# A change to a kernel

A Trainium2 kernel in Tile. Each change is traced through the code before it is run; then its result is given, and at the end why.

## The inputs

From the reference program:

~~~python
D_MODEL = 1024
BATCH = 1
SEQ = 512
DEPTH = 2
HEAD_DIM = 64
ROT_DIM = HEAD_DIM // 4
ROPE_THETA = 500000.0
BLOCK_Q = 128
NORM_EPS = 1e-6
D_FF = 2816
DIL_PAIRS = ((128, 1), (512, 4), (2048, 16))
A_GROUPS = len(DIL_PAIRS)
A_SLOTS = 6
B_HEADS = 8
B_KV = 2
B_REP = B_HEADS // B_KV
CMP_BLOCK = 32
CMP_STRIDE = 16
CMP_HIDDEN = 2 * HEAD_DIM
SEL_BLOCK = 64
N_SELECT = 16
WINDOW = 512
FORCE_SCORE = 1e4
C_HEADS = 6
A_WIDTH = A_SLOTS * HEAD_DIM
B_WIDTH = B_HEADS * HEAD_DIM
C_WIDTH = C_HEADS * HEAD_DIM
MIX_WIDTH = A_WIDTH + B_WIDTH + C_WIDTH
A_IN = 3 * A_GROUPS * A_WIDTH
B_Q_IN = B_WIDTH
B_KV_IN = 3 * 2 * B_KV * HEAD_DIM
B_GATE_IN = 3 * B_HEADS
B_IN = B_Q_IN + B_KV_IN + B_GATE_IN
C_IN = 3 * C_WIDTH
IN_WIDTH = A_IN + B_IN + C_IN
kernel_name = 'hybrid_dilated_nsa_stickbreak_macaron'
_drawn_inputs = setup_inputs
def setup_inputs(seed: int = 0) -> dict:
    key = jax.random.key(seed)
    ks = jax.random.split(key, 24)
    def nrm(k, shape, fan_in):
        return jax.random.normal(k, shape, jnp.float32) * (fan_in ** -0.5)
    def gain(k, shape):
        return 1.0 + 0.01 * jax.random.normal(k, shape, jnp.float32)
    L = DEPTH
    x = jax.random.normal(ks[0], (BATCH, SEQ, D_MODEL), jnp.float32)
    offset = jax.random.randint(ks[1], (BATCH, 1), 0, 1024)
    positions = (offset + jnp.arange(SEQ, dtype=jnp.int32)[None, :]).astype(jnp.int32)
    return {
        'x': x,
        'positions': positions,
        'norm_ffn1': gain(ks[2], (L, D_MODEL)),
        'ffn1_w1': nrm(ks[3], (L, D_MODEL, D_FF), D_MODEL),
        'ffn1_w3': nrm(ks[4], (L, D_MODEL, D_FF), D_MODEL),
        'ffn1_w2': nrm(ks[5], (L, D_FF, D_MODEL), D_FF),
        'norm_mix': gain(ks[6], (L, D_MODEL)),
        'w_in': nrm(ks[7], (L, D_MODEL, IN_WIDTH), D_MODEL),
        'cmp_pe_k': 0.1 * jax.random.normal(ks[8], (L, CMP_BLOCK, HEAD_DIM), jnp.float32),
        'cmp_w1_k': nrm(ks[9], (L, CMP_BLOCK * HEAD_DIM, CMP_HIDDEN), CMP_BLOCK * HEAD_DIM),
        'cmp_w2_k': nrm(ks[10], (L, CMP_HIDDEN, HEAD_DIM), CMP_HIDDEN),
        'cmp_pe_v': 0.1 * jax.random.normal(ks[11], (L, CMP_BLOCK, HEAD_DIM), jnp.float32),
        'cmp_w1_v': nrm(ks[12], (L, CMP_BLOCK * HEAD_DIM, CMP_HIDDEN), CMP_BLOCK * HEAD_DIM),
        'cmp_w2_v': nrm(ks[13], (L, CMP_HIDDEN, HEAD_DIM), CMP_HIDDEN),
        'w_gate': nrm(ks[14], (L, D_MODEL, 3 * D_MODEL), D_MODEL),
        'w_up': nrm(ks[15], (L, MIX_WIDTH, D_MODEL), B_WIDTH),
        'w_out': nrm(ks[16], (L, D_MODEL, D_MODEL), D_MODEL),
        'norm_ffn2': gain(ks[17], (L, D_MODEL)),
        'ffn2_w1': nrm(ks[18], (L, D_MODEL, D_FF), D_MODEL),
        'ffn2_w3': nrm(ks[19], (L, D_MODEL, D_FF), D_MODEL),
        'ffn2_w2': nrm(ks[20], (L, D_FF, D_MODEL), D_FF),
        'norm_final': gain(ks[21], (D_MODEL,)),
    }
def setup_inputs(seed=0):
    import zlib
    import numpy as np
    out = dict(_drawn_inputs(seed))
    spreads = {}
    factors = {'norm_ffn1': 8.0,
     'norm_mix': 8.0,
     'cmp_pe_k': 8.0,
     'cmp_pe_v': 14.064,
     'norm_ffn2': 8.0,
     'norm_final': 30.101}
    for name, (base, spread) in spreads.items():
        noise = np.random.default_rng([zlib.crc32(name.encode()), seed]).standard_normal(out[name].shape)
        drawn = base * np.exp(spread * noise) if base else spread * noise
        out[name] = jnp.asarray(drawn.astype(out[name].dtype))
    for name, factor in factors.items():
        out[name] = (out[name] * factor).astype(out[name].dtype)
    return out
~~~

## The kernel

This version passes the check below. Parts that the changes do not touch are left out, as marked.

~~~python
from collections import deque
from contextlib import ExitStack
import concourse.bass as bass
import concourse.tile as tile
from concourse import mybir
from concourse._compat import with_exitstack
F32 = mybir.dt.float32
F32R = mybir.dt.float32r
I32 = mybir.dt.int32
AF = mybir.ActivationFunctionType
ALU = mybir.AluOpType
AX = mybir.AxisListType
S = 512
# ... lines 14 to 20 stand in the diff
EPS = 1e-6
NEG = -1.0e30
INV_FREQ = (1.0, 0.1939227432012558, 0.03760603070259094, 0.007292664609849453, 0.0014142135623842478,
            0.00027424818836152554, 5.3182957344688475e-05, 1.0313385246263351e-05)
MAGIC = 12582912.0
CHUNK = 1024
def _split(v, bits, parts):
    import math
    out = []
    for _ in range(parts - 1):
        if v == 0.0:
            out.append(0.0)
            continue
        e = math.floor(math.log2(abs(v)))
        q = 2.0 ** (e - bits + 1)
        p = math.trunc(v / q) * q
        out.append(p)
        v -= p
    out.append(v)
    return out
class Unit:
    def __init__(self, make, need=None, gap=0.0, tiles=0, pt=False):
        self.make, self.need, self.gap, self.tiles, self.pt = make, need, gap, tiles, pt
        self.t_fin = self.p_fin = not pt
        self.due, self.kind = 0.0, ""
class Trunk:
    def __init__(self, ctx, tc, ins, out):
        self.ctx, self.tc, self.nc, self.ins, self.out = ctx, tc, tc.nc, ins, out
        self.done, self.over, self.obs = set(), set(), {}
# ... lines 50 to 56 left out
        self.wp = pool("wp", bufs=2)
        self.dp = pool("dp", bufs=2, space=bass.MemoryType.DRAM)
        self.acc_p = pool("acc", bufs=4, space=PS)
        self.s_p = pool("sps", bufs=1, space=PS)
        self.t_p = pool("tps", bufs=2, space=PS)
        self.o_p = pool("ops", bufs=1, space=PS)
    def mm(self, out, lhsT, rhs, start, stop, **kw):
        n = 1
        for d in rhs.shape[1:]:
            n *= d
        if rhs.dtype == F32R and n >= 256:
            self.clock += n / 2.4
        else:
            self.clock += max(200.0, 4 * n / 2.4)
        self.nc.tensor.matmul(out, lhsT, rhs, start=start, stop=stop, **kw)
    def acc(self):
        return self.acc_p.tile([128, 512], F32, tag="acc", name="acc")
    def sps(self):
        return self.s_p.tile([128, 512], F32, tag="s", name="sps")
    def tps(self):
        return self.t_p.tile([128, 512], F32, tag="t", name="tps")
    def ops(self):
        return self.o_p.tile([128, 512], F32, tag="o", name="ops")
# ... lines 80 to 95 left out
    def load_x(self, gi):
# ... lines 97 to 100 left out
        for i, nm in enumerate(("norm_ffn1", "norm_mix", "norm_ffn2")):
# ... lines 102 to 113 left out
        self.G = self.ctile([128, 120], F32, "G")
        ps = self.tps()
        self.transpose(ps[:, :120], gr[:120, :])
        nc.vector.tensor_copy(self.G, ps[:, :120])
        self.h, self.gh, self.gl, self.normed = [], [], [], gi
        pss = []
        for k in range(KD):
            ps = (self.acc, self.acc, self.acc, self.acc, self.tps, self.tps, self.sps, self.ops)[k]()
# ... lines 122 to 138 left out
    def after_traced(self):
        st = ExitStack()
        for e in (mybir.EngineType.DVE, mybir.EngineType.Pool, mybir.EngineType.Activation):
            last = next((i for i in reversed(self.nc.cur_bb.bb.instructions) if i.engine == e), None)
            if last is not None:
                st.enter_context(self.tc.issue_after(last))
        return st
    def mix_constants(self):
        nc = self.nc
        ct = self.ctile
        with self.tc.tile_pool(name="cw", bufs=1) as cw:
            def W(name, shape=(128, 64)):
# ... lines 151 to 184 left out
            for m, step in ((a1, 4096.0), (a2, 4096.0 * 1024.0)):
# ... lines 186 to 190 left out
                p3 = _split(phi, 12, 3)
# ... lines 192 to 243 left out
    def stat_add(self, k, h, square=None, stream=False, pin=False):
        nc = self.nc
        first = k == 0
        if first:
            self.ss = self.rp.tile([128, 512], F32, tag="ss", name="ss", bufs=1)
        t = self.ss if first else self.rp.tile([128, 512], F32, tag="hr", name="sq", bufs=2)
        if square:
            i = nc.scalar.activation(t, h, AF.Square)
            if pin:
                self.tc.keep_in_program_order(i)
        else:
            nc.gpsimd.tensor_tensor(t, h, h, op=ALU.mult)
        if not first:
            (nc.vector if stream else nc.gpsimd).tensor_tensor(self.ss, self.ss, t, op=ALU.add)
    def rstd(self, dil=False):
        nc = self.nc
        ps = self.tps()
# ... lines 261 to 266 left out
        ms, r, t, rq = tile_("ms"), tile_("r"), tile_("rt"), tile_("rq")
# ... lines 268 to 270 left out
        nc.vector.tensor_tensor(t, ms, r, op=ALU.mult)
# ... lines 272 to 277 left out
    def rbcast(self):
        nc = self.nc
        ps = self.tps()
# ... lines 281 to 283 left out
        self.Rb = self.rp.tile([128, 512], F32, tag="Rb", name="Rb", bufs=1)
        nc.scalar.activation(self.Rb, ps, AF.Copy)
    def scaled(self, k, src, gi, pin=False):
        nc = self.nc
        g = self.G[:, gi * 8 + k:gi * 8 + k + 1]
        hi = self.gp.tile([128, 512], F32R, tag="gh", name="gh")
        lo = self.gp.tile([128, 512], F32R, tag="gl", name="gl")
        i = nc.scalar.activation(hi, src, AF.Copy, scale=g)
        if pin:
            self.tc.keep_in_program_order(i)
        nc.vector.scalar_tensor_tensor(lo, src, g, hi.bitcast(F32), op0=ALU.mult, op1=ALU.subtract)
        self.gh.append(hi)
        self.gl.append(lo)
    def norm(self, gi):
        if self.normed == gi:
            return
        self.normed, self.gh, self.gl = gi, [], []
        for k in range(KD):
            self.scaled(k, self.h[k], gi)
    def wsplit(self, srcs, nk, n):
        nc = self.nc
        m = nk * n
        raw = self.wp.tile([128, CHUNK], F32, tag="raw", name="raw", bufs=3)
        v = raw[:, :m].rearrange("p (k c) -> p k c", k=nk)
        for c0, cn, src in srcs:
            nc.sync.dma_start(v[:, :, c0:c0 + cn], src.rearrange("(k p) c -> p k c", p=128))
        his, los = [], []
        kk = CHUNK // 2 // n
        for k in range(0, nk, kk):
            x = v[:, k:min(k + kk, nk)]
            hi, lo = self.wtiles(x.shape[1], n)
            nc.scalar.activation(hi, x, AF.Copy)
            nc.vector.tensor_tensor(lo, x, hi.bitcast(F32), op=ALU.subtract)
# ... lines 317 to 319 left out
    def wtiles(self, k, n):
        return [self.wp.tile([128, CHUNK // 2], F32R, tag=t, name=t, bufs=4)[:, :k * n]
                .rearrange("p (k c) -> p k c", k=k) for t in ("whi", "wlo")]
    def wload(self, src, nk, n):
        raw = self.wp.tile([128, CHUNK], F32, tag="raw", name="raw", bufs=3)
        v = raw[:, :nk * n].rearrange("p (k c) -> p k c", k=nk)
        self.nc.sync.dma_start(v, src.rearrange("(k p) c -> p k c", p=128))
        return v
    def start_stream(self, *queues):
        self.queues = [[iter(q), None] for q in queues]
        self.nsplit = 0
        self.job = self.cur = self.run = self.rest = None
        self.fetch()
    def fetch(self):
        self.cur = None
        e = self.job and next(self.job, None)
        if not e:
            self.job = None
            for q in self.queues:
                if q[1] is None:
                    q[1] = next(q[0], None)
                if q[1] and (q[1][0] is None or q[1][0]()):
# ... lines 342 to 347 left out
    def later(self, n=99):
        while n and self.rest:
            if next(self.rest, 1):
                self.rest = None
            n -= 1
    def step(self):
        if self.run is None:
            if self.cur is None:
                self.fetch()
                if self.cur is None:
                    return False
            use, w, n = self.cur
            self.fetch()
            self.later(n)
            self.run = use(*w)
# ... lines 363 to 365 left out
    def until(self, cond):
        while not cond():
            if not self.step():
                raise RuntimeError("the stream of weights is stuck")
    def weave(self, units):
# ... lines 371 to 378 left out
        def resume(u):
            r = next(u.gen, None)
            if r is None:
                act.remove(u)
            else:
                u.kind, u.due = r[0], self.clock + r[1]
        while pend or act:
            u = next((u for i, u in enumerate(act) if u.due <= self.clock and may(i)), None)
            if u is not None:
                resume(u)
                continue
            p = pend[0] if pend and len(act) < 7 and (pend[0].need is None or pend[0].need()) and (
                sum(a.tiles for a in act) + pend[0].tiles <= 6) else None
            if p is not None and self.clock >= launch:
                pend.popleft()
                p.gen = p.make(p)
                act.append(p)
                launch = self.clock + p.gap
                resume(p)
                continue
            if self.step():
                continue
            times = [u.due for i, u in enumerate(act) if may(i)] + ([launch] if p is not None else [])
# ... lines 402 to 408 stand in the diff
            for ci, kn in enumerate(kcuts):
                def use(hi, lo, k0=k0, kn=kn, ci=ci):
# ... lines 411 to 417 stand in the diff
                            cs = slice(j * 128, (j + 1) * 128)
                            for k in range(kj, min(kj + 2, kn)):
                                g = k0 + k
                                self.mm(p, hi[k][:, cs], xh[g], start=(g == 0), stop=False)
                                self.mm(p, hi[k][:, cs], xl[g], start=False, stop=False)
                                self.mm(p, lo[k][:, cs], xh[g], start=False, stop=(g == nk - 1))
                                if each and g == nk - 1:
                                    each(j, p)
                                if k < kn - 1 or j == 0:
                                    yield 0
                    if ci < len(after) and after[ci]:
                        after[ci]()
                    if post and k0 + kn == nk:
                        post(ps)
                    yield 1
# ... lines 433 to 454 stand in the diff
            st["fp"] = st["cm"].__enter__()
        def finished():
# ... lines 457 to 747 stand in the diff
        n = sum(w for _, w in cols)
        ps = []
        tok = (lambda t, j: t.rearrange("p (m c) -> p c m", c=4)[:, j, :]) if dil else (
            lambda t, j: t[:, j * 128:(j + 1) * 128])
        def entries():
            for ci, k0 in enumerate(range(0, KD, kn)):
                srcs, o = [], 0
                for c, w in cols:
                    srcs.append((o, w, W[k0 * 128:(k0 + kn) * 128, c:c + w]))
                    o += w
                def use(hi, lo, k0=k0, ci=ci):
                    if k0 == 0:
                        if pre:
                            pre()
                        ps.extend(self.acc() for _ in range(4))
                    for j in range(4):
                        p = ps[j][:, :n]
                        for k in range(kn):
                            g = k0 + k
                            xh, xl = tok(self.gh[g], j), tok(self.gl[g], j)
                            self.mm(p, xh, hi[k], start=(g == 0), stop=False)
                            self.mm(p, xl, hi[k], start=False, stop=False)
                            self.mm(p, xh, lo[k], start=False, stop=(g == KD - 1))
                            if k < kn - 1:
                                yield 0
                        if k0 + kn == KD:
                            evac(j, ps[j])
                        if j < 3:
                            yield 0
                    if ci < len(after) and after[ci]:
                        after[ci]()
                    if k0 + kn == KD and post:
                        post()
                    yield 1
                yield srcs, kn, n, use
        return ready, entries()
    def rope(self, x, dil, H):
        nc = self.nc
        c0 = 4 if dil else 0
        shp = [128, 4, H, 16]
        cos = self.cos[:, c0:c0 + 4, None, :].to_broadcast(shp)
        sin = self.sin[:, c0:c0 + 4, None, :].to_broadcast(shp)
        ta, tb = self.et("ra"), self.et("rb")
        a = ta[:, :64 * H].rearrange("p (t h d) -> p t h d", t=4, h=H)
        b = tb[:, :64 * H].rearrange("p (t h d) -> p t h d", t=4, h=H)
# ... lines 793 to 795 left out
        nc.gpsimd.tensor_tensor(x[:, :, :, 0:8], a[:, :, :, 0:8], b[:, :, :, 8:16], op=ALU.subtract)
        nc.gpsimd.tensor_tensor(x[:, :, :, 8:16], a[:, :, :, 8:16], b[:, :, :, 0:8], op=ALU.add)
    def st(self, dt, name):
        return self.mp.tile([128, 512], dt, tag="st", name=name, bufs=12)
    def trans4(self, view):
        ps = self.tps()
# ... lines 802 to 804 left out
    def q_stacks(self, view):
        nc = self.nc
        ps = self.trans4(view)
        out = []
        for h in range(2):
            t = self.st(F32R, "qs")
            own = slice(64 * h, 64 * h + 64)
            oth = slice(64 - 64 * h, 128 - 64 * h)
            nc.scalar.activation(t[own], ps[own], AF.Copy)
            nc.vector.tensor_tensor(t[oth], ps[own], t[own].bitcast(F32), op=ALU.subtract)
            out.append(t)
        return out
    def k_dup(self, view):
        nc = self.nc
        ps = self.trans4(view)
        hi, lo = self.st(F32R, "kh"), self.st(F32R, "kl")
        nc.scalar.activation(hi, ps, AF.Copy)
        nc.vector.tensor_tensor(lo, ps, hi.bitcast(F32), op=ALU.subtract)
        return hi, lo
    def scores(self, ps, q, k, i, n):
        self.mm(ps, q[:, i * 128:(i + 1) * 128], k[0][:, :n], start=True, stop=False)
        self.mm(ps, q[:, i * 128:(i + 1) * 128], k[1][:, :n], start=False, stop=True)
    def v_split(self, V2, j, ps, heads, r):
        nc = self.nc
        src = ps.rearrange("p (h d) -> p h d", d=64)
        hi, lo = V2[:, j, :heads, 0:64], V2[:, j, :heads, 64:128]
        nc.scalar.activation(hi, src, AF.Copy, scale=r)
        nc.vector.scalar_tensor_tensor(lo, src, r, hi.bitcast(F32), op0=ALU.mult, op1=ALU.subtract)
    def attend(self, U, u, q, k, chain, V2, h, O, new, first, last, end):
        nc = self.nc
        es = []
        if u == 0:
            ps, e = self.sps(), self.et("e")
# ... lines 838 to 842 left out
        else:
            for i in (2, 3):
                n = 128 * (i + 1)
                ps, e = self.sps(), self.et("e")
# ... lines 847 to 854 left out
        for b in range(0, len(blocks), 2):
            T = self.tps()
# ... lines 857 to 864 left out
            else:
                c0 = 0
# ... lines 867 to 873 left out
        U.t_fin = True
# ... lines 875 to 886 left out
        U.p_fin = True
# ... lines 888 to 895 left out
        hi = self.mp.tile([128, 512], F32R, tag="oh", name="oh", bufs=5)
        lo = self.mp.tile([128, 512], F32R, tag="ol", name="ol", bufs=5)
        nc.scalar.activation(hi, src, AF.Copy)
        nc.vector.tensor_tensor(lo, src, hi.bitcast(F32), op=ALU.subtract)
        return hi, lo
    def c_inputs(self, l, p):
        nc = self.nc
        c = self.cin[p] = {}
        def pre():
# ... lines 905 to 909 left out
        def evac(j, ps):
            r, rq = self.r[:, j:j + 1], self.rq[:, j:j + 1]
            nc.scalar.activation(c["nq"][:, j, :], ps[:, 0:128], AF.Copy, scale=rq)
            nc.scalar.activation(
                c["nk"][:, j, :].rearrange("p (h r d) -> p h r d", h=2, r=2),
                ps[:, 128:256].rearrange("p (h d) -> p h d", h=2)[:, :, None, :].to_broadcast([128, 2, 2, 64]),
                AF.Copy, scale=r)
            self.v_split(c["v"], j, ps[:, 256:384], 2, r)
        return self.project_in(l, [(C_IN0 + t * 384 + p * 128, 128) for t in range(3)], 2, False, evac, pre,
                               lambda: self.done.add(("c", l, p)),
                               after=(None, None, lambda: self.rstd(True), self.rbcast) if p == 0 else ())
# ... lines 921 to 933 left out
    def c_unit(self, l, p, h, u):
# ... lines 935 to 945 left out
        def make(U):
            c = self.cin[p]
            def first(O):
# ... lines 949 to 951 left out
            def end(O):
                if u == 1:
                    if h == 0:
                        c["of"] = self.mp.tile([128, 512], F32, tag="of", name="of", bufs=1)
                    self.head_out(O["t"], h, c["of"])
                    O["free"] = self.clock + 2500
                    if h == 1:
                        self.oc.append(self.o_split(c["of"]))
                        self.done.add(("co", l, p))
                        if p == 2:
                            self.done.add(("cdone", l))
# ... lines 963 to 967 left out
    def gate(self, l, mx, mq, out, ready=None, keep=None):
        nc = self.nc
        def post(ps):
            for j, p in enumerate(ps):
                t = out(j)
                nc.vector.tensor_tensor(t, p, self.Rb, op=ALU.mult)
                nc.scalar.activation(t, t, AF.Tanh, scale=0.5)
                if keep:
                    keep(j, t)
        return self.proj(self.ins["w_gate"][l], 0, (4, 4), mx * D + mq * 256, lambda: (self.gh, self.gl), post,
                         ready=ready)
    def up(self, l, r0, mq, o, post, ready=None, load=None):
# ... lines 980 to 987 left out
        for mq in range(4):
            yield self.gate(l, 2, mq, lambda j, mq=mq: out(j, mq),
                            lambda mq=mq: (("mixing", l) if mq < 4 else ("co", l, 1) if mq < 2 else ("cmp", l)) in self.done)
    def up_first(self, l, o, ready):
        nc = self.nc
        for mq in range(4):
            def post(ps, mq=mq):
                for j in range(2):
                    y = self.y[2 * mq + j]
                    nc.vector.scalar_tensor_tensor(y, y, 1.0, ps[j], op0=ALU.add, op1=ALU.mult)
# ... lines 998 to 1002 left out
        for mq in range(n):
# ... lines 1004 to 1008 left out
    def merge(self, l, mx, r0, o, ready):
        nc = self.nc
        for mq in range(4):
# ... lines 1012 to 1015 left out
            def load(mq=mq, ts=ts):
                for j in range(2):
                    nc.sync.dma_start(out(j, ts), self.gates[mx, mq][:, j, :])
            def post(ps, mq=mq, ts=ts):
                for j in range(2):
                    y = self.y[2 * mq + j]
                    nc.vector.scalar_tensor_tensor(ts[j], ts[j], 1.0, ps[j], op0=ALU.add, op1=ALU.mult)
                    (nc.gpsimd if mx else nc.vector).tensor_tensor(y, y, ts[j], op=ALU.add)
                if mq == 3:
                    self.done.add(("merge", l, mx))
# ... lines 1026 to 1030 left out
    def project_out(self, l):
        nc = self.nc
        yh, yl, h = [], [], []
        def pre():
            for k in range(KD):
                hi = self.gp.tile([128, 512], F32R, tag="gh", name="yh")
                lo = self.gp.tile([128, 512], F32R, tag="gl", name="yl")
# ... lines 1038 to 1041 left out
        for mq in range(4):
            def post(ps, mq=mq):
                for j in range(2):
                    m = 2 * mq + j
                    t = self.rp.tile([128, 512], F32, tag="hr", name="hr", bufs=2)
                    nc.sync.dma_start(t, self.spill[:, m, :])
                    hn = self.hp.tile([128, 512], F32, tag="h", name="h")
                    nc.vector.scalar_tensor_tensor(hn, ps[j], 0.5, t, op0=ALU.mult, op1=ALU.add)
                    h.append(hn)
                    self.stat_add(m, hn)
                if mq == 3:
                    self.h = h
                    self.done.add(("out", l))
            yield self.proj(self.ins["w_out"][l], 0, (4, 4), mq * 256, lambda: (yh, yl), post,
                            pre=pre if mq == 0 else None,
                            ready=lambda: ("merge", l, 0) in self.done and ("merge", l, 1) in self.done)
    def b_inputs(self, l):
# ... lines 1059 to 1062 left out
        def evac_q(j, ps):
            for p in range(4):
                nc.scalar.activation(b["q"][p][:, j, :], ps[:, p * 128:(p + 1) * 128], AF.Copy,
                                     scale=self.rq[:, j:j + 1])
        yield self.project_in(l, [(B_IN0, 512)], 2, False, evac_q, pre_q)
        b["v"], b["k"], b["nk"] = [], [None, None], []
        for br in range(2):
            def pre(br=br):
                if br == 0:
                    b["v"] = [self.mp.tile([128, 4, 2, 128], F32R, tag="v2", name="vb", bufs=3) for _ in range(2)]
                    b["natc"] = self.mp.tile([128, 4, 256], F32, tag="nat", name="natc", bufs=2)
                    b["gl"] = self.mp.tile([128, 4, 24], F32, tag="gl", name="glog", bufs=1)
                b["nk"].append(self.mp.tile([128, 4, 2, 2, 64], F32, tag="nat", name="natk", bufs=2))
            def evac(j, ps, br=br):
                r = self.r[:, j:j + 1]
                if br == 0:
                    nc.scalar.activation(b["natc"][:, j, :], ps[:, 0:256], AF.Copy, scale=r)
                    ps = ps[:, 256:512]
                else:
                    nc.vector.tensor_scalar(b["gl"][:, j, :], ps[:, 256:280], r, None, op0=ALU.mult)
                nc.scalar.activation(b["nk"][br][:, j], ps[:, 0:128].rearrange("p (g d) -> p g d", g=2)[:, :, None, :]
                                     .to_broadcast([128, 2, 2, 64]), AF.Copy, scale=r)
                self.v_split(b["v"][br], j, ps[:, 128:256], 2, r)
            def post(br=br):
                if br == 1:
                    glf = b["gl"].rearrange("p t n -> p (t n)")
                    nc.scalar.activation(glf, glf, AF.Tanh, scale=0.5)
                    nc.vector.tensor_scalar(glf, glf, 0.5, 0.5, op0=ALU.mult, op1=ALU.add)
                    b["g"] = b["gl"].rearrange("p t (h b) -> p t h b", b=3)
                self.done.add(("b", l, br))
            need = (("bk", l, 0),) if br else (("cp", l, 2), ("co", l, 1))
            ready = lambda need=need: all(f in self.done for f in need)
# ... lines 1095 to 1116 left out
    def b_compress(self, l):
        nc, ins = self.nc, self.ins
        def make(U):
            b, mp = self.b, self.mp
            hid = []
            for kv in range(2):
# ... lines 1123 to 1125 left out
                for g in range(2):
# ... lines 1127 to 1130 left out
                    src = x2.rearrange("p (c t) -> p t c", t=16)
# ... lines 1132 to 1134 left out
                w1 = ins[("cmp_w1_k", "cmp_w1_v")[kv]][l]
# ... lines 1136 to 1152 left out
                hd = mp.tile([128, 2, 31], F32, tag=f"hid{kv}", name="hid", bufs=1)
# ... lines 1154 to 1156 left out
            w2 = mp.tile([128, 3, 64], F32, tag="cw2", name="cw2", bufs=1)
# ... lines 1158 to 1231 left out
    def b_unit(self, l, h, br, u):
        nc = self.nc
        pair, hh, g = h // 2, h % 2, h // 4
# ... lines 1235 to 1255 left out
            def end(O):
                if h == 3 and br == 0 and u == 1:
                    self.done.add(("cqfree", l))
                if br == 1 and u == 1:
                    if hh == 0:
                        b["of"] = self.mp.tile([128, 512], F32, tag="of", name="of", bufs=1)
                    self.head_out(O["t"], hh, b["of"])
                    O["free"] = self.clock + 2500
                    if hh == 1:
                        self.ob.append(self.o_split(b["of"]))
                        if h == 7:
                            self.done.add(("bdone", l))
# ... lines 1268 to 1281 left out
            def evac(j, ps, g=g, dil=dil):
                r = self.r[:, 4 * dil + j:4 * dil + j + 1]
                nc.scalar.activation(a["nat"][g][:, j, :], ps[:, 0:256], AF.Copy, scale=r)
                nc.vector.tensor_scalar(a["v"][g][:, j, :], ps[:, 256:384], r, None, op0=ALU.mult)
            def post(g=g, dil=dil):
                self.rope(a["nat"][g].rearrange("p t (h d) -> p t h d", d=64), dil, 4)
                self.done.add(("a", l, p, g))
# ... lines 1289 to 1324 left out
    def a_unit(self, l, p):
        nc = self.nc
        def make(U):
# ... lines 1328 to 1407 left out
            O = self.ops()
# ... lines 1409 to 1449 left out
        src = O.rearrange("p (c m) -> p m c", c=4)
        hv, lv = (t.rearrange("p (m c) -> p m c", c=4) for t in (hi, lo))
        nc.scalar.activation(hv, src, AF.Copy)
        nc.vector.tensor_tensor(lv, src, hv.bitcast(F32), op=ALU.subtract)
# ... lines 1454 to 1515 left out
        self.gb = [self.gp.tile([128, 512], F32, tag="gl", name="gb") for _ in range(2)]
        self.o = [[self.gp.tile([128, 512], F32, tag="gh", name="o") for _ in range(2)] for _ in range(4)]
        self.sm = self.gp.tile([128, 512], F32, tag="gl", name="so")
# ... lines 1519 to 1525 left out
    def part_out(self, mq):
        nc = self.nc
        cs = slice((mq % 2) * 256, (mq % 2) * 256 + 256)
        pss = [self.tps(), self.tps() if mq < 3 else self.sps()]
        for jj in range(2):
            for k in range(2):
                for j in (2 * jj, 2 * jj + 1):
                    c = (j % 2) * 256 + k * 128
                    self.transpose(pss[jj][:, c:c + 128], self.h[2 * mq + k][:, j * 128:(j + 1) * 128])
        for j in range(4):
            sq = self.gp.tile([128, 512], F32, tag="gl", name="sq")[:, 0:256]
            v = pss[j // 2][:, (j % 2) * 256:(j % 2) * 256 + 256]
            nc.scalar.activation(sq, v, AF.Square, accum_out=self.so[:, j, mq:mq + 1])
            if mq < 3:
                nc.vector.tensor_tensor(self.o[j][mq // 2][:, cs], v, self.gb[mq // 2][:, cs], op=ALU.mult)
        return pss
    def finish(self):
        nc = self.nc
        ms, r, t = (self.sm[:, 16 + 4 * i:20 + 4 * i] for i in range(3))
        nc.scalar.activation(t, self.so[:, :, 0], AF.Sqrt)
        pss = self.part_out(3)
        nc.vector.tensor_reduce(ms, self.so, axis=AX.X, op=ALU.add)
# ... lines 1548 to 1550 left out
        nc.vector.tensor_tensor(t, ms, r, op=ALU.mult)
# ... lines 1552 to 1583 left out
        t.start_stream(jobs(), (j for l in range(depth) for j in t.side_jobs(l)))
# ... lines 1585 to 1596 left out
def kernel(**inputs):
# ... lines 1598 to 1603 left out
    for name in _INS:
        a = _np.ascontiguousarray(_np.asarray(inputs[name]))
        arrays[f"in_{name}_dram"] = a
        ins[name] = nc.dram_tensor(f"in_{name}_dram", a.shape, mybir.dt.from_np(a.dtype), kind="ExternalInput").ap()
# ... lines 1608 to 1612 left out
~~~

## The check

Each version is built for the chip and then run in the instruction-level simulator with its race detector on. The run must end, and the outputs must be finite and agree with the reference within bounds. A version can fail by a data race, a semaphore race, a deadlock, NaN or inf, wrong values, a read of memory that it has not written, or a refusal by the build. The simulator fills memory that was never written with NaN and refuses most reads of bytes that still belong to an earlier tile. Tile gives a tile its slot at its first write; tiles of one tag take their slots in the order in which the code first writes them, while other ready work may be reordered; a deadlock over slots is found when the kernel is built.

## Change 1, to the kernel above

~~~diff
--- before.py
+++ after.py
@@ -14,7 +14,6 @@
 D = 1024
 KD = D // 128
 DFF = 2816
-THIRDS = ((0, 6), (6, 8), (14, 8))
 A_IN = 3456
 B_IN0 = A_IN
 C_IN0 = A_IN + 512 + 768 + 24
@@ -402,7 +401,7 @@
             if not times:
                 raise RuntimeError("the units are stuck")
             self.clock = max(self.clock, min(times))
-    def proj(self, W, r0, kcuts, c0, xs, post, pre=None, ready=None, after=(), each=None):
+    def proj(self, W, r0, kcuts, c0, xs, post, pre=None, ready=None, after=(), each=None, banks=None):
         ps, nk = [], sum(kcuts)
         def entries():
             k0 = 0
@@ -411,7 +410,7 @@
                     if k0 == 0:
                         if pre:
                             pre()
-                        ps.extend((self.acc(), self.acc()))
+                        ps.extend(b() for b in banks or (self.acc, self.acc))
                     xh, xl = xs()
                     for kj in range(0, kn, 2):
                         for j, p in enumerate(ps):
@@ -433,22 +432,12 @@
                 yield [(0, 256, W[r0 + k0 * 128:r0 + (k0 + kn) * 128, c0:c0 + 256])], kn, 256, use
                 k0 += kn
         return ready, entries()
-    PRODUCTS = ((0, 0, 0, 0), (4, 4, 0, 1), (1, 1, 1, 0), (6, 2, 1, 1), (3, 3, 2, 0), (5, 5, 2, 1), (2, 6, 3, 0))
-    def act(self, *a, **k):
-        self.nc.scalar.activation(*a, **k)
-    def dve(self, f, *a, **k):
-        getattr(self.nc.vector, f)(*a, **k)
-    def pool(self, f, *a, **k):
-        getattr(self.nc.gpsimd, f)(*a, **k)
     def ffn(self, l, w1, w3, w2, gi, nxt=None):
         nc = self.nc
         w1, w3, w2 = (self.ins[n][l] for n in (w1, w3, w2))
         G = lambda: (self.gh, self.gl)
-        st = {"x": [], "pull": []}
-        seg = THIRDS
-        last_f = seg[-1][0] + seg[-1][1] - 2
-        def pull():
-            st["pull"].pop(0)()
+        st = {"hi": [], "lo": []}
+        banks3 = ((self.sps, self.ops), (self.tps, self.tps))
         def begin():
             self.norm(gi)
             st["cm"] = self.tc.tile_pool(name=f"ffn{gi}", bufs=1)
@@ -457,291 +446,91 @@
             st["cm"].__exit__(None, None, None)
             self.done.add(("ffn", gi))
             self.over.add(("ffn", nxt))
-        def x_pair(p):
-            fp = st["fp"]
-            hi, lo = (fp.tile([128, 4, 256], F32R, tag=f"{t}{p}", name=t, bufs=1) for t in ("xh", "xl"))
-            w = fp.tile([128, 4, 256], F32, tag="w", name="hg", bufs=1)
-            T = fp.tile([128, 4, 256], F32, tag="T", name="T", bufs=1)
-            for j in range(2):
-                k = 2 * p + j
-                self.act(w[:, 2 * j:2 * j + 2].rearrange("p n c -> p (n c)"), self.h[k], AF.Copy,
-                         scale=self.G[:, gi * 8 + k:gi * 8 + k + 1])
-            self.differences(T, w.rearrange("p (a n) c -> p a n c", a=2), self.dve if 1 else self.pool)
-            self.act(hi, T, AF.Copy)
-            self.dve("tensor_tensor", lo, T, hi.bitcast(F32), op=ALU.subtract)
-            st["x"].append(tuple([g[2 * p][:, :256], g[2 * p + 1][:, :256], g[2 * p + 1][:, 256:]] +
-                                 [t[:, i] for i in range(4)] for g, t in ((self.gh, hi), (self.gl, lo))))
-        def w1w(f):
-            return 0 < f < last_f and 336 >> (f // 2) & 1
-        def xhook(i):
-            for p in range(4):
-                if (1, 1, 2, 2)[p] == i:
-                    x_pair(p)
         def job1(f):
             def silu(ps, v):
                 v += [st["fp"].tile([128, 512], F32, tag="a", name="a", bufs=2) for _ in range(2)]
-                src = ps
-                if len(ps) == 4:
-                    yield from self.combine(ps, [t[:, n * 256:n * 256 + 256] for t in v for n in range(2)])
-                    src = v
                 for j in range(2):
-                    self.dve('tensor_tensor', v[j], src[j], self.Rb, op=ALU.mult)
-                    self.act(ps[j], v[j], AF.Tanh, scale=0.5)
+                    nc.vector.tensor_tensor(v[j], ps[j], self.Rb, op=ALU.mult)
+                    nc.scalar.activation(ps[j], v[j], AF.Tanh, scale=0.5)
                 yield 0
                 for j in range(2):
-                    self.dve('scalar_tensor_tensor', v[j], ps[j], 1.0, v[j], op0=ALU.add, op1=ALU.mult)
+                    nc.vector.scalar_tensor_tensor(v[j], ps[j], 1.0, v[j], op0=ALU.add, op1=ALU.mult)
                     nc.gpsimd.tensor_tensor(v[j], v[j], self.Rb, op=ALU.mult)
                     yield j
             def post(ps, v):
                 self.later()
                 self.rest = silu(ps, v)
-                self.later(0 if len(ps) == 4 else 1)
+                self.later(1)
             v = []
             if f == 0:
                 held = []
-                def start():
-                    self.rstd()
-                    xhook(1)
                 def release():
                     self.rbcast()
                     post(held, v)
                     self.later()
-                    xhook(2)
-                    if w1w(2):
-                        pull()
-                return v, self.proj(w1, 0, (4, 4), 0, G, held.extend, pre=begin, after=(lambda: xhook(0), start)), release
+                return v, self.proj(w1, 0, (4, 4), 0, G, held.extend, pre=begin, after=(None, self.rstd)), release
             def half():
-                if f == 2:
-                    xhook(4)
-                if f < last_f and not w1w(f):
-                    pull()
                 if f == 14 and self.first_mix:
                     self.later()
                     self.first_mix = False
                     with self.after_traced():
                         self.mix_constants()
-            if w1w(f):
-                chunks = [(w1, 512 * i, f * 128, 2, 2 * i) for i in range(2)]
-                return v, self.wino(st, [((self.acc,) * 4, chunks, lambda: st["x"], lambda ps: post(ps, v))], True,
-                                    mid=half), None
             return v, self.proj(w1, 0, (4, 4), f * 128, G, lambda ps: post(ps, v), after=(half,)), None
-        def job3(f, v, hid, plain, late, release):
+        def job3(f, v, release):
             def evac(ps):
                 fp = st["fp"]
-                w = fp.tile([128, 2, 2, 256], F32, tag="w", name="w", bufs=1)
-                w2 = [w[:, j].rearrange("p n c -> p (n c)") for j in range(2)]
-                if len(ps) == 4:
-                    yield from self.combine(ps, [w[:, j, n] for j in range(2) for n in range(2)])
-                    ps = w2
+                w = fp.tile([128, 2, 512], F32, tag="w", name="w", bufs=1)
+                hi = fp.tile([128, 2, 512], F32R, tag=f"hh{f}", name="hh")
+                lo = fp.tile([128, 2, 512], F32R, tag=f"hl{f}", name="hl")
                 for j in range(2):
-                    self.dve('scalar_tensor_tensor', w2[j], ps[j], 0.25, v[j], op0=ALU.mult, op1=ALU.mult)
+                    nc.vector.scalar_tensor_tensor(w[:, j], ps[j], 0.25, v[j], op0=ALU.mult, op1=ALU.mult)
+                    nc.scalar.activation(hi[:, j], w[:, j], AF.Copy)
+                    st["hi"].append(hi[:, j])
+                    st["lo"].append(lo[:, j])
                 yield 0
-                hi = fp.tile([128, 7, 256], F32R, tag="hh", name="hh", bufs=4)
-                lo = fp.tile([128, 7, 256], F32R, tag="hl", name="hl", bufs=4)
-                if plain:
-                    parts = [(slice(0, 4), w.rearrange("p a n c -> p (a n) c"))]
-                else:
-                    T = fp.tile([128, 4, 256], F32, tag="T", name="T", bufs=1)
-                    self.differences(T, w, self.dve if late else self.pool)
-                    parts = [(0, w[:, 0, 0]), (slice(1, 3), w[:, 1]), (slice(3, 7), T)]
-                hid.append(([hi[:, i] for i in range(7)], [lo[:, i] for i in range(7)], hi, lo))
-                yield 0
-                for n, (sl, x) in enumerate(parts):
-                    held = None
-                    if n == 2 and not late:
-                        for _ in range(6):
-                            yield 0
-                        held = self.after_traced()
-                    i = nc.scalar.activation(hi[:, sl], x, AF.Copy)
-                    if late:
-                        self.tc.keep_in_program_order(i)
-                    self.dve('tensor_tensor', lo[:, sl], x, hi[:, sl].bitcast(F32), op=ALU.subtract)
-                    if held:
-                        held.close()
-                    yield 0
+                for j in range(2):
+                    nc.vector.tensor_tensor(lo[:, j], w[:, j], hi[:, j].bitcast(F32), op=ALU.subtract)
                 yield 1
             def post(ps):
                 self.later()
-                self.rest = evac(ps)
-                if f == last_f and not plain:
-                    for _ in range(2):
-                        self.later(1)
-                else:
-                    self.later(4 if len(ps) == 4 else 99)
-            if f == 0:
-                def ready():
-                    xhook(3)
-                    pull()
-                return self.proj(w3, 0, (4, 4), 0, G, post, after=(release, ready))
-            if f == last_f:
-                return self.proj(w3, 0, (4, 4), f * 128, G, post, after=((lambda: None) if plain else (lambda: (pull(), pull())),))
-            banks = (self.tps, self.tps, self.sps, self.ops)
-            chunks = [(w3, 512 * i, f * 128, 2, 2 * i) for i in range(2)]
-            return self.wino(st, [(banks, chunks, lambda: st["x"], post)], w1w(f + 2),
-                             None if f == last_f - 2 or w1w(f + 2) else pull)
-        made, jobs = {0: job1(0)}, []
-        for si, (f0, nf) in enumerate(seg):
-            hid, final = [], si == len(seg) - 1
-            plain = nxt is None and final
-            for f in range(f0, f0 + nf, 2):
-                v, j1, release = made.pop(f, None) or job1(f)
-                if f == 0 or f != f0:
-                    jobs.append(j1)
-                jobs.append(job3(f, v, hid, plain, f == f0 + nf - 2, release))
-            if not final:
-                f = f0 + nf
-                made[f] = job1(f)
-                jobs.append(made[f][1])
-            if not plain:
-                jobs.append(self.ffn_out(st, w2, f0, nf, hid, final, nxt, finished))
-                continue
-            for mq in range(4):
+                self.rest = evac(list(ps))
+                self.later(1)
+            return self.proj(w3, 0, (4, 4), f * 128, G, post, after=(release,), banks=banks3[f // 2 % 2])
+        for f in range(0, DFF // 128, 2):
+            v, j1, release = job1(f)
+            yield j1
+            yield job3(f, v, release)
+        cuts = (4, 4, 4, 4, 4, 2)
+        H = lambda: (st["hi"], st["lo"])
+        for mq in range(4):
+            if nxt is None:
                 def each(j, p, mq=mq):
                     m = 2 * mq + j
-                    self.dve('tensor_tensor', self.h[m], p, self.h[m], op=ALU.add)
+                    nc.vector.tensor_tensor(self.h[m], p, self.h[m], op=ALU.add)
                     if m == KD - 1:
                         finished()
-                def xs(hid=hid):
-                    return [[x[i][:, 2 * a:2 * a + 2].rearrange("p n c -> p (n c)") for x in hid for a in range(2)]
-                            for i in (2, 3)]
-                jobs.append(self.proj(w2, f0 * 128, (4, 4), mq * 256, xs, None, each=each, after=(
-                    self.gain_out if mq == 0 else lambda mq=mq: self.part_out(mq - 1),)))
-        yield from jobs
-    def differences(self, T, w, eng):
-        sub = lambda o, x, y: eng("tensor_tensor", o, x, y, op=ALU.subtract)
-        sub(T[:, 0], w[:, 0, 1], w[:, 0, 0])
-        sub(T[:, 1], w[:, 1, 1], T[:, 0])
-        sub(T[:, 2], w[:, 1, 1], w[:, 0, 1])
-        sub(T[:, 3], T[:, 1], w[:, 1, 0])
-    def combine(self, pss, o):
-        nc = self.nc
-        (p1, p6), (p2, p3), (p5, p7), (p4, _) = ((t[:, 0:256], t[:, 256:512]) for t in pss)
-        o0, o1, o2, o3 = o
-        add = lambda o, x, y: self.dve('tensor_tensor', o, x, y, op=ALU.add)
-        self.act(o3, p1, AF.Copy)
-        add(o0, p2, o3)
-        add(o2, p6, o3)
-        yield 0
-        add(o1, p5, o2)
-        add(o1, p3, o1)
-        yield 0
-        add(o3, p7, o2)
-        self.dve('tensor_tensor', o2, o3, p4, op=ALU.subtract)
-        add(o3, p5, o3)
-        yield 0
-    def wino(self, st, groups, onward, end=None, mid=None):
-        nc = self.nc
-        ahead = []
-        def load(c):
-            W, r0, c0, n, _ = c
-            raw = self.wload(W[r0:r0 + n * 256, c0:c0 + 256], 2 * n, 256)
-            S_ = st["fp"].tile([128, 3, 2, 128], F32, tag="S", name="S", bufs=2)[:, :, :n]
-            x = raw.rearrange("p (q a) (b c) -> p q a b c", a=2, b=2)
-            a11, a21, a12, a22 = x[:, :, 0, 0], x[:, :, 0, 1], x[:, :, 1, 0], x[:, :, 1, 1]
-            op = lambda i, y, z, o: nc.gpsimd.tensor_tensor(S_[:, i], y, z, op=o)
-            op(0, a21, a22, ALU.add)
-            op(1, S_[:, 0], a11, ALU.subtract)
-            op(2, a11, a21, ALU.subtract)
-            nc.gpsimd.tensor_tensor(a21, a12, S_[:, 1], op=ALU.subtract)
-            ahead.append((raw, S_))
-        for g in groups:
-            st["pull"].extend(lambda c=c: load(c) for c in g[1])
-        def split(v, S_, q):
-            self.nsplit += 1
-            parts = []
-            for x, kn, n in ((v[:, 2 * q:2 * q + 2], 2, 256), (S_[:, :, q], 3, 128)):
-                if n == 128 and self.nsplit % 2 == 0:
-                    hi, lo = (st["fp"].tile([128, 3, 128], F32R, tag=t, name=t, bufs=1) for t in ("wxh", "wxl"))
-                else:
-                    hi, lo = self.wtiles(kn, n)
-                self.act(hi, x, AF.Copy)
-                self.dve("tensor_tensor", lo, x, hi.bitcast(F32), op=ALU.subtract)
-                parts.append((hi, lo))
-            return tuple([r[:, 0, :128], r[:, 1, :128], r[:, 1, 128:], s[:, 0], s[:, 1], s[:, 2], r[:, 0, 128:]]
-                         for r, s in zip(*parts))
-        def entries():
-            for gi, (banks, chunks, xs, post) in enumerate(groups):
-                pss = []
-                for ci, (_, _, _, n, q0) in enumerate(chunks):
-                    for q in range(n):
-                        first, last = ci == q == 0, ci == len(chunks) - 1 and q == n - 1
-                        def prepare(q=q, n=n):
-                            w = split(*ahead[0], q)
-                            if q == n - 1:
-                                ahead.pop(0)
-                                if onward and st["pull"]:
-                                    st["pull"].pop(0)()
-                            return w
-                        def use(hi, lo, q=q0 + q, pss=pss, first=first, last=last, banks=banks, post=post, xs=xs, gi=gi):
-                            if first:
-                                pss.extend(f() for f in banks)
-                            xh, xl = xs()[q][:2]
-                            for wi, xi, bank, hf in self.PRODUCTS:
-                                o = pss[bank][:, hf * 256:hf * 256 + 256]
-                                self.mm(o, hi[wi], xh[xi], start=first and hf == 0, stop=False, skip_group_check=True)
-                                self.mm(o, hi[wi], xl[xi], start=False, stop=False, skip_group_check=True)
-                                self.mm(o, lo[wi], xh[xi], start=False, stop=last, skip_group_check=True)
-                                yield 0
-                            if first and mid:
-                                mid()
-                            if last:
-                                post(pss)
-                                if gi == len(groups) - 1 and end:
-                                    end()
-                            yield 1
-                        yield None, None, None, use, prepare, 1 if len(groups) == 1 else 3
-        return None, entries()
-    def ffn_out(self, st, W, f0, nf, hid, stats, nxt, finished):
-        np = nf // 2
-        groups = []
-        for mq in range(4):
-            def post(pss, mq=mq):
+                after = (self.gain_out if mq == 0 else lambda mq=mq: self.part_out(mq - 1),)
+                yield self.proj(w2, 0, cuts, mq * 256, H, None, each=each, after=after)
+                continue
+            def post(ps, mq=mq):
                 self.later()
-                self.rest = self.ffn_add(st, mq, pss, stats, nxt, finished)
-                while stats and mq == 3 and ("ffn", nxt) not in self.over:
+                self.rest = self.ffn_add(mq, list(ps), nxt, finished)
+                while mq == 3 and ("ffn", nxt) not in self.over:
                     self.later(1)
-            banks = (self.acc,) * 4 if (mq + stats) % 2 else (self.tps, self.tps, self.sps, self.ops)
-            chunks = [(W, (f0 + 2 * q) * 128, mq * 256, min(2, np - q), q) for q in range(0, np, 2)]
-            groups.append((banks, chunks, lambda: hid, post))
-        return self.wino(st, groups, True)
-    def ffn_add(self, st, mq, pss, stats, nxt, finished):
-        nc = self.nc
-        (p1, p6), (p2, p3), (p5, p7), (p4, _) = ((t[:, 0:256], t[:, 256:512]) for t in pss)
-        (h11, h12), (h21, h22) = ((h[:, 0:256], h[:, 256:512]) for h in self.h[2 * mq:2 * mq + 2])
-        U = st["fp"].tile([128, 4, 256], F32, tag="T", name="U", bufs=1)
-        u1, u2, u3, u4 = (U[:, i] for i in range(4))
-        add = lambda o, x, y: nc.vector.tensor_tensor(o, x, y, op=ALU.add)
-        padd = lambda o, x, y: nc.gpsimd.tensor_tensor(o, x, y, op=ALU.add)
-        nc.scalar.activation(u1, p1, AF.Copy)
-        add(h11, p2, h11)
-        yield 0
-        add(u2, p6, u1)
-        padd(h11, h11, u1)
-        yield 0
-        add(u4, p5, u2)
-        yield 0
-        add(h12, p3, h12)
-        padd(h12, h12, u4)
-        yield 0
-        add(u3, p7, u2)
-        yield 0
-        nc.vector.tensor_tensor(h21, h21, p4, op=ALU.subtract)
-        padd(h21, h21, u3)
-        yield 0
-        add(h22, p5, h22)
-        padd(h22, h22, u3)
-        if stats:
-            if mq == 3:
-                finished()
-                for _ in range(2):
-                    yield 0
-            for m in (2 * mq, 2 * mq + 1):
-                yield 0
-                self.stat_add(m, self.h[m], nc.scalar, True, True)
-                if nxt is not None:
-                    if m == 0:
-                        self.normed, self.gh, self.gl = nxt, [], []
-                    self.scaled(m, self.h[m], nxt, True)
+            yield self.proj(w2, 0, cuts, mq * 256, H, post)
+    def ffn_add(self, mq, ps, nxt, finished):
+        nc = self.nc
+        ms = (2 * mq, 2 * mq + 1)
+        for m, p in zip(ms, ps):
+            nc.vector.tensor_tensor(self.h[m], p, self.h[m], op=ALU.add)
+        if mq == 3:
+            finished()
+        for m in ms:
+            yield 0
+            self.stat_add(m, self.h[m], nc.scalar, True, True)
+            if m == 0:
+                self.normed, self.gh, self.gl = nxt, [], []
+            self.scaled(m, self.h[m], nxt, True)
         yield 1
     def project_in(self, l, cols, kn, dil, evac, pre=None, post=None, ready=None, after=()):
         W = self.ins["w_in"][l]
~~~

### Trace

1. The diff by hunk.
- `THIRDS` goes.
- `proj` gains `banks=None`; its PSUM tiles come from `banks` or from two `acc`.
- `PRODUCTS`, `act`, `dve`, `pool`, `x_pair`, `w1w`, `xhook`, `pull` go. `st` now holds lists "hi" and "lo"; `banks3` names `sps`/`ops` and `tps`/`tps`.
- `job1`: always two `acc` banks; tag "a" stays at bufs=2.
- `job3`: tag "w" becomes [128,2,512]; tags `hh{f}`, `hl{f}` are [128,2,512], one each per f.
- The w2 products run over all 22 blocks with `cuts = (4, 4, 4, 4, 4, 2)`.
- `differences`, `combine`, `wino`, `ffn_out` go. `ffn_add` is rewritten on two full banks.

2. Removed names. `THIRDS`, `PRODUCTS`, `differences`, `combine`, `wino`, `ffn_out` had their printed uses inside the removed text. `self.act`, `self.dve`, `self.pool` have no remaining use in the printed lines; `act` in `weave` is a local list. Some lines are left out, and no dangling use is assumed there.

3. SBUF. Does the pool `ffn{gi}` outgrow the old one? New bytes per partition: a 2×2048, w 4096, hh 11×4096, hl 11×4096, together 98304. Old: xh/xl 8×4096, w 4096, T 4096, a 4096, hh and hl 8×7168, S 2×3072, wxh/wxl 2×1536, together 111616. The new pool is 13312 bytes smaller, also while `mix_constants` opens "cw" at f=14. Tags `hh14` to `hl20` come later than "cw", but the total still lies under the old one.

4. Shapes. `range(0, 22, 2)` gives f = 0, 2, ..., 20, eleven trips, so "hi" and "lo" hold 22 entries of [128,512]. The cuts sum to 22, so `stop=(g == nk - 1)` falls at g=21. In the last cut kn=2 and kj=0: j=0 takes k=0,1 and `each(0, p)` comes at g=21, then j=1 the same. A chunk is at most 4×256 = 1024 floats, exactly `CHUNK`; the cut of 2 takes one weight pair. Every output is [128,512] fp32, one 2 KiB bank.

5. PSUM, f=0. `begin` runs, then `acc` 0 and 1 accumulate. After the second cut, `rstd` takes a `tps`, and `held` keeps the two banks. `job3(0)` takes `banks3[0]`: `sps`, `ops`. After its first cut, `release` calls `rbcast`, which takes a `tps`. Could `rbcast` meet a `tps` held open by the running job? No: `job3(0)` holds none. `self.Rb` is then written before `silu` reads it.

6. PSUM, middle trip f=14. `job1(14)` calls `half` after its first cut: `self.later()` at the latest finishes the work of `job3(12)`, whose banks were `banks3[0]`. `mix_constants` finds both `tps` done, since `job3(10)` was drained at `job1(12)`'s post at the latest. `job3(14)` takes 14//2%2 = 1, `tps` twice, afterwards. The single-slot `sps` and `ops` recur at every second job3, with their `evac` reads in between.

7. Last trip f=20: `job1` is the eleventh pair and sits on `acc` 0,1; `job3` has `sps`, `ops`. w2 then uses `acc` 2,3 for mq=0, 0,1 for mq=1, and 2,3 for mq=2. Is `ffn_add(0)` written before mq=2 starts a group on `acc` 2,3? The mq=1 `post` opens with `self.later()`, which drains it at the latest. Each group starts with `start=(g == 0)` on a whole bank of its own, so the zero region that the Trainium skill's PSUM page describes holds no second open group. Tanh writes into `ps[j]` do not matter to the next `first_mm`.

8. Tag "a", two slots, two tiles per f. `silu(f+2)` writes only in the post of `job1(f+2)`, and the post of `job3(f)` has run `self.later(1)`, which holds the sole reads of `v[j]` by `evac`. The "w" slot is last read by the `lo` subtraction, in the second part of `evac`; the next post's `self.later()` at the latest traces that before the next "w".

9. Are hi and lo written before w2 reads them? `hi` is filled in the first part of `evac`, `lo` in the second. After f=20 only `later(1)` has run, so `lo` of 20 and 21 is outstanding when w2 begins. Those are read in the sixth cut. `step` calls `self.later(n)` before each `use`. How n is set for a four-field entry stands in left-out lines of `fetch`. The old final segment bounds it: after `post` with two `later(1)` calls, its hi and lo writes were still outstanding, and an ordinary `proj` read them in its second cut. So these entries advance the generator; one advance suffices here and six steps come before the read.

10. The next norm's inputs. After `finished`, `ffn_add` at mq=3 still owes `scaled(6)` and `scaled(7)`. The next `proj` reads gh[6] in its second cut through the same list object. Two advances are needed; the old `ffn_add` owed four at the same place (two extra `yield 0`, then the pair), with the same consumer in layer 1's first ffn. The debt is smaller now. `rstd`, after the second cut, follows the last `stat_add`.

11. Slot order of gh and gl. `scaled(0)` in `ffn_add` reuses slots read by the w1 and w3 products; all of these are yielded before any w2 job, so the pinned ScalarE instruction waits only on earlier PE work. `gain_out` at mq=0 reuses the same tags behind the same products.

12. `finished` closes the pool. For nxt None it comes at `m == KD - 1` inside `each`, after the last product of j=1; j=0's products precede it. Otherwise it comes from `post`, after all products. No later line touches `fp`. The `while` loop ends because the first advance at mq=3 reaches `finished`, which adds ("ffn", nxt).

13. Operands. `scalar_tensor_tensor(w[:, j], ps[j], 0.25, v[j])` and the h addition each have one PSUM tensor, within the VectorE limit that the Trainium skill gives. GpSimd sees only `v[j]` and `self.Rb`, both SBUF. The F32R operands are written as F32R by ScalarE and VectorE.

14. Values. v = (1+tanh(x/2))·x·Rb, times 0.25 times the raw w3 product, gives half of silu(x)·gate; `h += p` adds it. All three split products remain, and Winograd's cancellation is gone.

15. Weighing. No fault followed from the printed lines. The riskiest new access is the read of `lo` at g=20 and 21, written by a deferred generator; `self.later(n)` in `step`, bounded by the old last segment, closes it. Next is `banks3` on single-slot pools, closed by the `self.later()` in each post. The forecast is a pass, with the left-out lines of `fetch` as the remaining doubt.

Verdict before the run: it passes the check (chance of passing: 91 in 100).

### Result

The version passed the check. It also gave the right result on a Trainium2 chip.

## Why change 1 passed

A near version deadlocked:

~~~text
DeadlockException: Deadlock detected!
Tile tps_362 (needed by I-363, InstMatmult from kernel.py::70) is waiting for a slot of tag 't' of pool 'tps' (bufs=2); all of that tag's slots are held by tps_336, tps_337.
Tile whi_422 (needed by I-424, InstActivation from kernel.py::314) is waiting for a slot of tag 'whi' (without tag= or offset=, a tile's tag is its name) of pool 'wp' (bufs=4); all of that tag's slots are held by whi_328, whi_332, whi_381, whi_385.
Tile raw_538 (needed by I-539, InstDMACopy from kernel.py::308) is waiting for a slot of tag 'raw' (without tag= or offset=, a tile's tag is its name) of pool 'wp' (bufs=3); all of that tag's slots are held by raw_420, raw_458, raw_498.
[cut]
~~~

From that version to this one:

~~~diff
--- before.py
+++ after.py
@@ -438,5 +438,5 @@
         G = lambda: (self.gh, self.gl)
         st = {"hi": [], "lo": []}
-        banks3 = ((self.tps, self.tps), (self.sps, self.ops))
+        banks3 = ((self.sps, self.ops), (self.tps, self.tps))
         def begin():
             self.norm(gi)
~~~

The easiest place to break is the first w3 product. `job3(0)` opens its two PSUM banks and, after the first of its two cuts, `after=(release,)` calls `rbcast`, which takes `ps = self.tps()`. At that moment four more blocks of the same accumulation are due, so its banks cannot be freed: their reader, `evac`, comes only from `post` after the second cut. Pool `tps` has two slots.

Here `banks3[f // 2 % 2]` with f = 0 gives `(self.sps, self.ops)`, so a `tps` slot stays free for `rbcast`. Later w3 products may take both `tps`, because `release` is `None` for them. At f = 14, `mix_constants` runs inside `job1`, which sits on `acc`, after `self.later()`.

The near version swaps only the order of `banks3`. Its `job3(0)` then holds both `tps`; the message shows tps_336 and tps_337 holding tag 't' with bufs=2 while tps_362 waits. Those two are likely `job3(0)`'s banks and tps_362 likely `rbcast`'s. The waiting matmul stands before the ones that would finish the group, and `whi` and `raw` probably back up behind it. The rule is slot counting, from the code and the message: on an engine that `manual_schedule` keeps in the written order, a tile cannot be claimed mid-group when the group itself holds every slot of that tag.

The trace in hindsight. Step 5 decided it: "`job3(0)` holds none" is exactly what the near version breaks.

Step 9 is false: "after `post` with two `later(1)` calls, its hi and lo writes were still outstanding, and an ordinary `proj` read them". Two calls applied only when not `plain`, with `wino` as consumer; the ordinary `proj` was the `plain` case, and it called `self.later(99)`. Step 15 leans on that bound.

Step 8: "writes only in the post" is false; `silu` writes `v[j]` again after `yield 0`.

Step 11: "waits only on earlier PE work" is false; it also needs `self.h[m]`, added by VectorE.

Steps 9 and 10 rested on how left-out lines of `fetch` set n. The pass settles that hi, lo and gh were ready in time.

To carry over. When a product's PSUM banks move to another pool, check each `after` hook that runs while its group is still open: where `manual_schedule` keeps the matmuls in the written order, the hook's own tile must not need a tag whose slots that product already holds in full.
